# A change to a kernel

A Trainium2 kernel in raw Bass. Each change is traced through the code before it is run; then its result is given, and at the end why.

## The inputs

From the reference program:

~~~python
D_MODEL = 1024
BATCH = 1
SEQ = 256
DEPTH = 2
DEC_BATCH = 8
DEC_SEQ = 8
PAST_LEN = 2048
PAGE_SIZE = 128
HEAD_DIM = 64
N_HEADS = 8
N_KV_HEADS = 2
GROUP = N_HEADS // N_KV_HEADS
ATTN_DIM = N_HEADS * HEAD_DIM
KV_DIM = N_KV_HEADS * HEAD_DIM
WINDOW = 128
ATTN_SCALE = HEAD_DIM ** -0.5
CONV_DIM = 256
CONV_WIDTH = 3
N_MEM = 256
MEM_HEADS = 4
MEM_DIM = MEM_HEADS * HEAD_DIM
N_BRANCH = 3
IN_DIM = ATTN_DIM + 2 * KV_DIM + 3 * CONV_DIM + MEM_DIM + N_BRANCH * D_MODEL
D_FF = 2816
N_EXPERTS = 8
TOP_K = 2
N_DENSE = (DEPTH + 1) // 2
N_MOE = DEPTH // 2
ALPHA = (2 * DEPTH) ** 0.25
BETA = (8 * DEPTH) ** -0.25
LN_EPS = 1e-5
kernel_name = "hybrid_swa_sink_shortconv_memxattn_moe_deepnorm_step"
~~~

The reference program's inputs, by name, type and shape:

~~~text
x_prompt: float32 [1, 256, 1024]
x_sample: float32 [8, 8, 1024]
mem_prompt: float32 [1, 256, 1024]
cache_win_k: float32 [2, 8, 128, 2, 64]
cache_win_v: float32 [2, 8, 128, 2, 64]
cache_conv: float32 [2, 8, 2, 256]
cache_mem_k: float32 [2, 8, 256, 4, 64]
cache_mem_v: float32 [2, 8, 256, 4, 64]
w_in: float32 [2, 1024, 4864]
conv_w: float32 [2, 3, 256]
sink: float32 [2, 8]
p_attn: float32 [2, 512, 1024]
p_conv: float32 [2, 256, 1024]
p_mem: float32 [2, 256, 1024]
w_o: float32 [2, 1024, 1024]
w_mem_k: float32 [2, 1024, 256]
w_mem_v: float32 [2, 1024, 256]
ln1_g: float32 [2, 1024]
ln1_b: float32 [2, 1024]
ln2_g: float32 [2, 1024]
ln2_b: float32 [2, 1024]
ffn_w_gate: float32 [1, 1024, 2816]
ffn_w_up: float32 [1, 1024, 2816]
ffn_w_down: float32 [1, 2816, 1024]
router_w: float32 [1, 1024, 8]
router_b: float32 [1, 8]
exp_w_gate: float32 [1, 8, 1024, 2816]
exp_w_up: float32 [1, 8, 1024, 2816]
exp_w_down: float32 [1, 8, 2816, 1024]
~~~

## The kernel

This version passes the check below. Parts that the changes do not touch are left out, as marked.

~~~python
from contextlib import ExitStack
import concourse.bass as bass
from concourse import mybir
F32 = mybir.dt.float32
F32R = mybir.dt.float32r
BF16 = mybir.dt.bfloat16
I32 = mybir.dt.int32
U32 = mybir.dt.uint32
ALU = mybir.AluOpType
ACT = mybir.ActivationFunctionType
AX = mybir.AxisListType.X
P = 128
D = 1024
KD = D // P
# ... lines 15 to 18 left out
T = NP + NS
HD = 64
NEG = -1.0e30
SCALE = HD ** -0.5
ALPHA = 4 ** 0.25
# ... lines 24 to 29 stand in the diff
UNIT = 2048
RING = 6
HI_RING = 3
HALVES = (slice(0, UNIT // 2), slice(UNIT // 2, UNIT))
RING_MOE = 11
AHEAD = HI_RING - 1
# ... lines 36 to 40 left out
          + [3840 + 256 * i for i in range(4)]
          + [1792 + 256 * i for i in range(4)])
def layer_units(l):
    z = [("z", l, i) for i in range(19)]
# ... lines 45 to 51 stand in the diff
UNIT_OF = {u: n for n, u in enumerate(STREAM)}
HIDDEN = [(512 * h, min(512, FF - 512 * h)) for h in range(6)]
def matrix_units(kind, first, halves):
    units = []
    for h in range(first, first + halves):
        at, width = HIDDEN[h]
        units += [(kind, at, width, k, UNIT // width) for k in range(0, KD, UNIT // width)]
# ... lines 59 to 70 left out
MOE_FIRST = RING_MOE - 3
# ... lines 72 to 108 left out
def beside_units():
    after = {0: [], 1: [("event", "memk", 0, 0)], 3: []}
# ... lines 111 to 118 left out
    order = {"pv": 0, "event": 1, "scores": 2}
    for w in after:
        after[w].sort(key=lambda x: 3 if x[0] == "event" and x[1] != "probs" else order[x[0]])
# ... lines 122 to 127 left out
for _u in layer_units(0):
# ... lines 129 to 134 left out
    else:
        OUTS += [("wo", 2 * _u[2]), ("wo", 2 * _u[2] + 1)]
OUT_NO = {o: n for n, o in enumerate(OUTS)}
OUT_SIGNAL, _mid = {}, 0
for _k, _u in enumerate(layer_units(0)):
    _n = {"z": 2, "wo": 2, "pattn": 4, "pconv": KD, "pmem": KD}[_u[0]]
    for _m in range(_n):
        _mid += _m < _n - 1
        OUT_SIGNAL[OUTS[len(OUT_SIGNAL)]] = (_k, _m == _n - 1, _mid)
# ... lines 144 to 149 stand in the diff
        end = nc.sbuf_usable_end
        place = {"at": base}
        def at(name, shape, dt, offset):
            words = 1
            for s in shape[1:]:
                words *= s
            assert offset + 4 * words <= end, (name, offset + 4 * words - end)
            return nc.alloc_sbuf_tensor_at(name, shape, dt, offset=offset)
        def take(name, shape, dt=F32):
# ... lines 159 to 164 left out
        def sem(name):
            return ctx.enter_context(nc.semaphore(name))
        ring_at = place["at"]
        raw = [at(f"raw{s}", [P, UNIT], F32, ring_at + 4 * UNIT * s) for s in range(RING)]
        low = [at(f"low{s}", [P, UNIT], F32R, ring_at + 4 * UNIT * s) for s in range(RING)]
        place["at"] = ring_at + 4 * UNIT * RING
        high = [take(f"high{s}", [P, UNIT], F32R) for s in range(HI_RING)]
# ... lines 172 to 175 left out
        mean_of = take("mean_of", [P, P])
# ... lines 177 to 183 left out
        eps = take("eps", [P, 1])
        std_at = place["at"]
        std = take("std", [P, T])
# ... lines 187 to 198 left out
        mix_at = place["at"]
        gate = take("gate", [P, KD, T])
        sq_dense = at("sq_dense", [P, KD, T], F32, mix_at)
# ... lines 202 to 227 left out
        xstage = at("xstage", [P, 3, D], F32, mix_at)
        mstage = at("mstage", [P, 2, D], F32, mix_at + 12288)
        mTh = at("mTh", [P, KD, NP], F32R, oah_at)
        mTl = at("mTl", [P, KD, NP], F32R, oah_at + 8192)
        mtok = at("mtok", [P, 2, 2, 256], F32, mix_at + 36864)
        vstage = at("vstage", [76, P], F32, mix_at + 40960)
        hTh = at("hTh", [P, 22, T], F32R, mix_at)
# ... lines 235 to 240 stand in the diff
        xsam = take("xsam", [P, D], F32R)
        xel = take("xel", [P, KD, 2 * P], F32R)
        acc = take("acc", [P, 3, D])
# ... lines 244 to 246 left out
        ygh = take("ygh", [P, 2, D], F32R)
# ... lines 248 to 285 left out
        raw_moe = raw + [at(f"raw{s}", [P, UNIT], F32, ext_at + 4 * UNIT * (s - RING))
                         for s in range(RING, RING_MOE)]
        gain = at("gain", [P, D], F32, ring_at + 4 * UNIT)
        shift = at("shift", [P, D], F32, ring_at + 4 * UNIT + 4 * D)
        low_moe = low + [at(f"low{s}", [P, UNIT], F32R, ext_at + 4 * UNIT * (s - RING))
                         for s in range(RING, RING_MOE)]
        ps = ctx.enter_context(nc.psum_tensor("ps", [P, 8, 512], F32))
# ... lines 293 to 298 stand in the diff
        unit_done = sem("unit_done")
        zeroed = sem("zeroed")
        ld_x = [sem(f"ld_x{t}") for t in range(3)]
# ... lines 302 to 333 left out
        ld_memk = sem("ld_memk")
        ld_memv = sem("ld_memv")
        ld_wink = sem("ld_wink")
# ... lines 337 to 343 stand in the diff
        std_done = sem("std_done")
        rstd_done = sem("rstd_done")
        normed = sem("normed")
# ... lines 347 to 351 left out
        ff_h = sem("ff_h")
        ff_hi = sem("ff_hi")
        ff_lo = sem("ff_lo")
        down_mm = sem("down_mm")
# ... lines 356 to 400 left out
        START = [(bank, k % 3, 4 * (k // 3)) for k, bank in enumerate((2, 3, 4, 5, 6, 7))]
# ... lines 402 to 411 left out
        def attention_out(j):
# ... lines 413 to 422 left out
            if kind == "smem":
                for a in range(2):
                    for p in range(2):
                        h = slice(64 * a, 64 * a + 64)
                        src = ps[h, 3, 128 * p:128 * p + 128].rearrange("p (b c) -> p b c", c=32)[
# ... lines 428 to 436 left out
        def unit_source(u):
# ... lines 438 to 444 left out
            if kind == "pconv":
                return A["p_conv"][l].rearrange("(k p) n -> p k n", p=P)
            if kind == "pmem":
                return A["p_mem"][l].rearrange("(k p) n -> p k n", p=P)
            if kind == "wo":
                return A["w_o"][l].rearrange("(k p) n -> p k n", p=P)[:, :, 256 * i:256 * i + 256]
            if kind == "fg":
                return A["ffn_w_gate"][0].rearrange("(k p) n -> p k n", p=P)[:, :, 256 * i:256 * i + 256]
# ... lines 453 to 459 stand in the diff
        def _(sp):
            for t in range(2):
                sp.dma_start(xstage[:, t, :], A["x_prompt"][0, 128 * t:128 * t + 128, :]).then_inc(ld_x[t], 16)
            sp.dma_start(xstage[0:64, 2, :], A["x_sample"].rearrange("b t d -> (b t) d")).then_inc(ld_x[2], 16)
            for h in range(2):
                ks = slice(4 * h, 4 * h + 4)
                sp.dma_start(tiled(raw[0], 256)[:, ks], unit_source(STREAM[0])[:, ks]).then_inc(ld_first[h], 16)
            for n, u in enumerate(STREAM):
                if n == 0:
                    continue
                if n == 1:
                    for t in range(2):
                        sp.dma_start(mstage[:, t, :], A["mem_prompt"][0, 128 * t:128 * t + 128, :]).then_inc(ld_mem, 16)
                s = n % RING
                if n >= RING:
                    sp.wait_ge(unit_done, n - RING + 1)
                if u[0] == "pattn":
                    rows = A["p_attn"][u[1]].rearrange("(a g d) n -> a d g n", a=2, g=4)
                    for a in range(2):
                        sp.dma_start(tiled(raw[s], 512)[64 * a:64 * a + 64],
# ... lines 480 to 486 stand in the diff
                unit = EXPERT[m % NX]
                s = (m + MOE_FIRST) % RING_MOE
                if unit[0] == "d":
                    i = unit[1]
                    src = A["exp_w_down"][0][expert(e), 256 * i:256 * i + 256, :]
                    sp.dma_start(tiled(raw_moe[s], D), src.rearrange("o (k p) n -> p (o k) n", p=P)).then_inc(ld[s], 16)
                    return
                kind, at, width, k, nk = unit
                src = A["exp_w_gate" if kind == "g" else "exp_w_up"][0][expert(e), P * k:P * (k + nk), at:at + width]
                sp.dma_start(tiled(raw_moe[s], width), src.rearrange("o (k p) n -> p (o k) n", p=P)).then_inc(ld[s], 16)
            def pair_of_experts(step):
                experts = [(step * 2 + i) % NE for i in range(3)]
                for m in range(2, NPAIR + 2):
                    sp.wait_ge(unit_done, step * NPAIR + (N_DENSE - RING_MOE + m + 1))
                    expert_unit(experts[m // NX], m)
            sp.wait_ge(pv_mm, 2 * NJ)
            sp.wait_ge(tr_mm, 2 * N_EVENTS)
            for m in range(2):
                expert_unit(0, m)
            sp.wait_ge(unit_done, N_DENSE)
            sp.wait_ge(dma_mid, 16 * (8 + 20 * 2))
            for step in range(PAIRS - 1):
                pair_of_experts(step)
            sp.wait_ge(rt_total, 1)
# ... lines 511 to 513 left out
            sp.wait_ge(unit_done, total * NPAIR + (N_DENSE - RING_MOE + 5))
            for buf, name in ((gain, "ln2_g"), (shift, "ln2_b")):
                sp.dma_start(buf[:, :], A[name][1:2, :].to_broadcast([P, D])).then_inc(ld_gb, 16)
            for t, (t0, tn) in enumerate(TILES):
                sp.wait_ge(fin_cp, t + 1)
                dst = (O["y_prompt"][0, t0:t0 + tn, :] if t < 2
                       else O["y_sample"].rearrange("b t d -> (b t) d"))
                sp.dma_start(dst, yout[0:tn, t, :]).then_inc(dma_y, 16)
            sp.wait_ge(dma_y, 16 * 3)
        @block.gpsimd
        def _(pool):
            steps = [0]
            def link(ins):
                steps[0] += 1
                ins.then_inc(pchain, 1)
                pool.wait_ge(pchain, steps[0])
# ... lines 530 to 532 left out
            pool.memset(mean_of[:, :], 1.0 / D).then_inc(const, 1)
# ... lines 534 to 538 left out
            pool.memset(eps[:, :], EPS).then_inc(const, 1)
# ... lines 540 to 543 left out
            for i, name in enumerate(("ln1_g", "ln1_b", "ln2_g", "ln2_b")):
                pool.dma_start(vstage[16 * i:16 * i + 16, :],
                               A[name].rearrange("l (k p) -> (l k) p", p=P)).then_inc(ld_vec, 16)
            pool.dma_start(vstage[64:76, :], A["conv_w"].rearrange("l w (k p) -> (l w k) p", p=P)).then_inc(ld_vec, 16)
# ... lines 548 to 555 left out
            pool.wait_ge(ld[UNIT_OF[MEM_UNITS[-1]]], 16)
            load_mem_k(0, 0)
            load_mem_v(0, 0)
            for l in range(2):
                pool.dma_start(sink_p[:, l, :], A["sink"][l:l + 1, :].to_broadcast([P, 8])).then_inc(ld_const, 16)
                for kv in range(2):
                    for b in range(4):
                        pool.dma_start(
                            sink_s[32 * b:32 * b + 32, l, kv:kv + 1],
                            A["sink"][l, 4 * kv:4 * kv + 4].unsqueeze(1).to_broadcast([4, 8]).unsqueeze(2)
                        ).then_inc(ld_const, 16)
            for i, (buf, name) in enumerate(((mtok, "mem_k_prompt"), (mv, "mem_v_prompt"))):
                for l in range(2):
                    pool.wait_ge(mem_cp, 2 * i + l + 1)
# ... lines 570 to 579 stand in the diff
                if l == 0:
                    for c in range(2):
                        for name, out in (("cache_win_k", "win_k_sample"), ("cache_win_v", "win_v_sample")):
                            pool.dma_start(O[out][c, :, 0:P - TS].rearrange("b j h d -> b (j h d)"),
                                           A[name][c, :, TS:P].rearrange("b j h d -> b (j h d)")).then_inc(dma_out, 16)
# ... lines 585 to 587 left out
                pool.dma_start(wstage[:, :, :], A["cache_win_k"][l].rearrange("b j h d -> j b (h d)")).then_inc(ld_wink, 16)
# ... lines 589 to 591 left out
                pool.dma_start(win_v[:, :, :], A["cache_win_v"][l].rearrange("b j h d -> j b (h d)")).then_inc(ld_winv, 16)
# ... lines 593 to 600 left out
                pool.dma_start(O["conv_prompt"][l, 0], uout[0:2, :]).then_inc(dma_mid, 16)
                pool.dma_start(O["conv_sample"][l].rearrange("b r c -> (b r) c"), uout[2:18, :]).then_inc(dma_mid, 16)
                if l == 0:
                    pool.wait_ge(tr_mm, e0 + EVENT_NO[("wink", 0, 0)] + 1)
# ... lines 605 to 610 stand in the diff
            pool.dma_start(rb[:, :], A["router_b"][0:1, :].rearrange("o e -> e o")).then_inc(ld_const, 16)
            link(pool.memset(ones[:, :], 1.0))
            link(pool.memset(slot[:, :, :].bitcast(F32), 0.0))
            link(pool.memset(ygh[:, :, :].bitcast(F32), 0.0))
# ... lines 615 to 624 left out
        def _(act):
            def hi(n):
                if n >= N_DENSE:
                    hi_moe(0, n - N_DENSE)
                    return
# ... lines 630 to 636 stand in the diff
                act.wait_ge(unit_done, step * NPAIR + (N_DENSE + m - HI_RING + 1))
                act.activation(high[(N_DENSE + m) % HI_RING][:, :], raw_moe[s][:, :], ACT.Copy).then_inc(hi_done, 1)
            def start_part(k):
                act.wait_ge(start_tr, k + 1)
                bank, t, f = START[k]
                t0, tn = TILES[t]
                src = ps[:, bank, :].rearrange("p (f t) -> p f t", t=P)[:, :, 0:tn]
                act.activation((xh if k < X_STARTS else mTh)[:, f:f + 4, t0:t0 + tn], src, ACT.Copy).then_inc(start_hi, 1)
            for h, done in ((0, first_hi), (1, hi_done)):
# ... lines 646 to 648 left out
                act.activation(high[0][:, HALVES[h]], raw[0][:, HALVES[h]], ACT.Copy).then_inc(done, 1)
            hi(1)
            act.wait_ge(const, CONSTS)
            def memory():
                for k in range(X_STARTS, len(START)):
                    start_part(k)
                for n, u in enumerate(MEM_UNITS):
                    hi(UNIT_OF[u] + AHEAD)
                    if n in (1, 2):
                        l = n - 1
                        act.wait_ge(mkT_tr, l + 1)
                        act.activation(mkT[:, l, :, :], ps[:, 4 + l, :].rearrange("p (a m) -> p a m", m=256),
                                       ACT.Copy).then_inc(mkT_cp, 1)
            def event_copy(l, e):
                kind, g, r = e
                act.wait_ge(tr_mm, l * N_EVENTS + EVENT_NO[e] + 1)
                if kind == "memk":
                    act.activation(mem_kT[:, 2 * r:2 * r + 2, :, :],
                                   ps_tr[:, :, :].rearrange("p b (a m) -> p b a m", m=256), ACT.Copy).then_inc(tr_cp, 1)
                elif kind == "kvtok":
# ... lines 669 to 672 left out
                    act.activation(uext[:, :, NP + 2:].rearrange("p f (b t) -> p f b t", t=TS + 2)[:, :, :, 0:2],
                                   ps_tr[:, 0, 384:416].rearrange("p (f b r) -> p f b r", f=2, r=2),
                                   ACT.Copy).then_inc(tr_cp, 1)
# ... lines 676 to 693 left out
            def exps(l, j):
# ... lines 695 to 703 left out
                for g in range(n):
                    src, scale = (sc, 1.0) if win else (ps_sc, SCALE)
                    last = act.activation(sc[:, g, 0:w], src[:, g, 0:w], ACT.Exp, bias=small[:, 8 + g:9 + g],
                                          scale=scale, accum_out=small[:, 16 + g:17 + g])
# ... lines 708 to 715 left out
            def z_copy(l, f):
                n = l * len(OUTS) + OUT_NO[("z", f)]
                wait_out(act, l, ("z", f))
                src = ps[:, n % 3, 0:T]
# ... lines 720 to 730 left out
                elif f < 2:
# ... lines 732 to 734 left out
                    for a in range(2):
                        h = slice(64 * a, 64 * a + 64)
                        last = act.activation(qm_diag[h, p, :, (2 * p + a) * 8:(2 * p + a) * 8 + 8],
                                              src[h, NP:T].rearrange("p (b t) -> p b t", t=8), ACT.Copy)
                else:
                    g = (f - 14) % 8
                    if f >= 22:
                        act.wait_ge(merge_done, l * len(MERGES)
# ... lines 743 to 758 stand in the diff
                    out, done = (xh, xh_done) if split else (x, x_done)
                    act.activation(out[:, f, :], sq[:, f, :], ACT.Identity, scale=g, bias=b).then_inc(done, 1)
            def mixer(l):
                units = layer_units(l)
                for i, u in enumerate(units):
                    n = UNIT_OF[u]
                    hi(n + AHEAD)
                    if u[0] == "z":
                        z_copy(l, 2 * u[2])
                        z_copy(l, 2 * u[2] + 1)
                        if u[2] == 7:
                            act.wait_ge(conv_done, l + 1)
                            act.activation(och[:, :, :], hbc[:, 4:6, :], ACT.Copy).then_inc(och_done, 1)
# ... lines 772 to 778 left out
                        else:
                            exps(l, work[1])
                    if u[0] == "pattn":
# ... lines 782 to 787 stand in the diff
                for half in range(2):
                    hi(UNIT_OF[("fg" if half == 0 else "fu", 0, i)] + AHEAD)
                    if half == 0 and i >= 1:
                        act.wait_ge(ff_h, i)
                        act.activation(hTh[:, 2 * i - 2:2 * i, :], hfull[:, (i - 1) % 2, :, :], ACT.Copy).then_inc(ff_hi, 1)
                    if half == 1:
                        act.wait_ge(unit_done, UNIT_OF[("fg", 0, i)] + 1)
                        if i >= 2:
                            act.wait_ge(ff_h, i - 1)
# ... lines 797 to 804 stand in the diff
            def xtok_hi(k):
                t, half = k % 3, slice(512 * (k // 3), 512 * (k // 3) + 512)
                act.wait_ge(xt_mm, k + 1)
                if t < 2:
                    act.activation(xtokh[:, t, half], ps[:, XT_BANK[k], :], ACT.Copy).then_inc(xt_hi, 1)
                else:
                    act.activation(xsam[:, half], ps[:, XT_BANK[k], :], ACT.Copy).then_inc(xt_hi, 1)
            def gathered(first, c, bank=7):
                act.wait_ge(gath_mm, first + (c + 1))
                act.activation(xeh[:, 2 * c:2 * c + 2, :], ps[:, bank, :].rearrange("p (f s) -> p f s", s=2 * P),
                               ACT.Copy).then_inc(xe_hi, 1)
            def hidden_hi(at, h):
                tiles = HIDDEN[h][1] // P
                act.wait_ge(e_tr, at + (h + 1))
                act.activation(heh[:, HID_TILE[h]:HID_TILE[h] + tiles, :],
                               ps[:, 6, 0:P * tiles].rearrange("p (f s) -> p f s", s=P), ACT.Copy).then_inc(e_hi, 1)
            act.wait_ge(rt_mm, 1)
            act.wait_ge(ld_const, CONST_LOADS + 32)
            act.activation(logitT[:, :], ps[0:NE, 0, 0:T], ACT.Identity, bias=rb[:, 0:1]).then_inc(rt_bias, 1)
# ... lines 824 to 827 left out
            def residual(k):
                half = slice(512 * (k // 3), 512 * (k // 3) + 512)
                act.wait_ge(xt_lo, k + 1)
                act.activation(acc[:, k % 3, half], ps[:, XT_BANK[k], :], ACT.Copy, scale=ALPHA).then_inc(acc_cp, 1)
# ... lines 832 to 838 left out
            act.activation(row_f[:, 2:3], eps[:, 0:1], ACT.Copy).then_inc(e_silu, 1)
            def pair_of_experts(step):
                act.activation(row_f[:, 3:4], eps[:, 0:1], ACT.Silu)
                for m in range(NPAIR):
# ... lines 843 to 852 left out
                    if n == NX - 1:
                        act.wait_ge(unit_done, step * NPAIR + (N_DENSE + m + 1))
                        act.wait_ge(slot_cp, step * 3 + 3)
                        act.activation(ygh[:, j, :], ps[:, 0:2, :].rearrange("p b n -> p (b n)"), ACT.Copy,
                                       scale=gs[:, j:j + 1]).then_inc(y_hi, 1)
# ... lines 858 to 864 left out
            def total_of(t):
                act.wait_ge(acc_done, 2 * t + 2)
                act.activation(yout[:, t, :], acc[:, t, :], ACT.Copy, accum_out=stat[:, t, 0:1]).then_inc(sum_done, 1)
            def deviation(t):
# ... lines 869 to 872 left out
                act.activation(stat[:, t, 3:4], stat[:, t, 2:3], ACT.Sqrt, scale=1.0 / D, bias=eps[:, 0:1]).then_inc(sdev_done, 1)
# ... lines 874 to 880 left out
        def _(dve):
            links = [0]
            def link(ins):
                links[0] += 1
                ins.then_inc(chain, 1)
                dve.wait_ge(chain, links[0])
            def lo_moe(step, m):
                s = (m + MOE_FIRST) % RING_MOE
                dve.wait_ge(hi_done, step * NPAIR + (N_DENSE + m + 1))
                dve.tensor_tensor(low_moe[s][:, :], raw_moe[s][:, :],
                                  high[(N_DENSE + m) % HI_RING][:, :].bitcast(F32), ALU.subtract).then_inc(lo_done, 1)
            def lo(n):
                if n >= N_DENSE:
# ... lines 894 to 901 stand in the diff
                src = ps[:, bank, :].rearrange("p (f t) -> p f t", t=P)[:, :, 0:tn]
                high_part, low_part = (xh, xl) if k < X_STARTS else (mTh, mTl)
                dve.wait_ge(start_hi, k + 1)
                dve.tensor_tensor(low_part[:, f:f + 4, t0:t0 + tn], src,
                                  high_part[:, f:f + 4, t0:t0 + tn].bitcast(F32), ALU.subtract).then_inc(start_lo, 1)
            for h, (before_it, done) in enumerate(((first_hi, first_lo), (hi_done, lo_done))):
# ... lines 908 to 910 left out
                dve.tensor_tensor(low[0][:, HALVES[h]], raw[0][:, HALVES[h]],
                                  high[0][:, HALVES[h]].bitcast(F32), ALU.subtract).then_inc(done, 1)
            lo(1)
            def memory():
                for k in range(X_STARTS, len(START)):
                    start_part(k)
                for n, u in enumerate(MEM_UNITS):
                    lo(UNIT_OF[u] + AHEAD)
                    dve.wait_ge(unit_done, UNIT_OF[u] + 1)
# ... lines 920 to 930 left out
            for bg in range(2):
                first, last_key = row_f[:, 2:3], row_f[:, 3:4]
# ... lines 933 to 989 left out
            def conv(l):
# ... lines 991 to 1006 left out
                dve.tensor_tensor(c_gate[:, :, :], c_gate[:, :, :], b_gate, ALU.mult).then_inc(conv_done, 1)
# ... lines 1008 to 1012 left out
            def merge(l, kind, f):
                n = l * len(OUTS) + OUT_NO[(kind, f)]
                wait_out(dve, l, (kind, f))
                if kind == "pconv":
                    dve.scalar_tensor_tensor(merged[:, f, :], gate[:, f, :], 1.0, ps[:, n % 3, 0:T],
                                             ALU.add, ALU.mult).then_inc(merge_done, 1)
                else:
                    link(dve.scalar_tensor_tensor(gate[:, f, :], gate[:, f, :], 1.0, ps[:, n % 3, 0:T], ALU.add, ALU.mult))
                    dve.tensor_tensor(merged[:, f, :], merged[:, f, :], gate[:, f, :], ALU.add).then_inc(merge_done, 1)
            def merged_lo(l, f):
# ... lines 1023 to 1043 stand in the diff
                        dve.wait_ge(xh_done, KD * L + f)
                        dve.tensor_tensor(xl[:, f - 1, :], x[:, f - 1, :], xh[:, f - 1, :].bitcast(F32),
                                          ALU.subtract).then_inc(xl_done, 1)
                    if vec is not None and f < KD:
                        dve.wait_ge(normed, KD * L + f + 1)
                        dve.tensor_scalar(x[:, f, :], sq[:, f, :], vecs[:, vec + f:vec + f + 1],
                                          vecs[:, vec + 16 + f:vec + 17 + f], ALU.mult, ALU.add).then_inc(x_new, 1)
            def mixer(l):
                pending = None
                for i, u in enumerate(layer_units(l)):
# ... lines 1054 to 1072 left out
                    if u == ("z", l, 8):
                        dve.wait_ge(och_done, l + 1)
                        dve.tensor_tensor(ocl[:, :, :], hbc[:, 4:6, :], och[:, :, :].bitcast(F32), ALU.subtract).then_inc(ocl_done, 1)
# ... lines 1076 to 1081 left out
                    for work in SLOTS.get(i, ()):
                        if work[0] == "pv":
                            o_low(l, work[1])
                        elif work[0] == "scores":
# ... lines 1086 to 1091 stand in the diff
            layer_norm(0, 0)
            def ffn_low(i):
                dve.wait_ge(ff_hi, i + 1)
                dve.tensor_tensor(hTl[:, 2 * i:2 * i + 2, :], hfull[:, i % 2, :, :],
                                  hTh[:, 2 * i:2 * i + 2, :].bitcast(F32), ALU.subtract).then_inc(ff_lo, 1)
            for i in range(NBLK):
                lo(UNIT_OF[("fg", 0, i)] + AHEAD)
                if i >= 1:
                    ffn_low(i - 1)
                lo(UNIT_OF[("fu", 0, i)] + AHEAD)
                dve.wait_ge(ff_silu, i + 1)
                dve.wait_ge(unit_done, UNIT_OF[("fu", 0, i)] + 1)
                if i >= 2:
                    dve.wait_ge(ff_lo, i - 1)
# ... lines 1106 to 1119 stand in the diff
            dve.wait_ge(x_done, KD)
            dve.memset(pos[:, :, :], 1.0e6)
            dve.memset(gates[:, :, :], 0.0)
            def xtok_lo(k):
                t, half = k % 3, slice(512 * (k // 3), 512 * (k // 3) + 512)
                dve.wait_ge(xt_hi, k + 1)
                if t < 2:
                    dve.tensor_tensor(xtokl[:, t, half], ps[:, XT_BANK[k], :], xtokh[:, t, half].bitcast(F32),
                                      ALU.subtract).then_inc(xt_lo, 1)
                else:
                    dve.tensor_tensor(xsam[64:128, half], ps[64:128, XT_BANK[k], :], xsam[64:128, half].bitcast(F32),
                                      ALU.subtract).then_inc(xt_lo, 1)
# ... lines 1132 to 1136 left out
            dve.tensor_tensor(pair[:, :, 0:1], top[:, :, 1:2], top[:, :, 0:1], ALU.subtract).then_inc(rt_diff, 1)
# ... lines 1138 to 1251 left out
            def centre(t):
                dve.wait_ge(mean_done, t + 1)
                dve.scalar_tensor_tensor(yout[:, t, :], acc[:, t, :], stat[:, t, 1:2], gain[:, :], ALU.add, ALU.mult
                                         ).then_inc(fin_g, 1)
# ... lines 1256 to 1276 left out
        def _(pe):
            def product(out, wh, wl, ah, al, first, last):
                pe.matmul(out, wh, ah, start=first, stop=False)
                pe.matmul(out, wl, ah, start=False, stop=False)
                return pe.matmul(out, wh, al, start=False, stop=last)
# ... lines 1282 to 1284 left out
            def start_part(k):
                bank, t, f0 = START[k]
# ... lines 1287 to 1296 left out
            def memory():
# ... lines 1298 to 1301 left out
                for n, u in enumerate(MEM_UNITS):
                    wh, wl = weights(UNIT_OF[u])
# ... lines 1304 to 1441 left out
            def free_bank(l, q):
# ... lines 1443 to 1445 left out
                if kind == "z":
                    pe.wait_ge(z_cp, l * 38 + f + 1)
                elif kind == "wo":
# ... lines 1449 to 1454 stand in the diff
                    if n == 0:
                        pe.wait_ge(first_lo, 1)
                        wh, wl = high[0], low[0]
                    else:
                        wh, wl = weights(n)
                    if u[0] in ("z", "wo"):
# ... lines 1461 to 1474 left out
                    if side_by_side:
                        qs = [OUT_NO[tile] for tile in tiles]
                        for k in range(KD):
                            if n == 0 and k % 4 == 0:
                                pe.wait_ge(start_lo, 3 * (k // 4) + 3)
                            if n == 0 and k == KD // 2:
                                pe.wait_ge(lo_done, 1)
# ... lines 1482 to 1493 left out
                    for m, tile in enumerate(() if side_by_side else tiles):
                        q = OUT_NO[tile]
                        free_bank(l, q)
                        for k in range(kn):
                            c = slice(width * k + 128 * m, width * k + 128 * m + 128)
                            last = product(ps[:, (l * len(OUTS) + q) % 3, 0:T], wh[:, c], wl[:, c],
# ... lines 1500 to 1505 stand in the diff
                    for work in SLOTS.get(i, ()):
                        if work[0] == "pv":
                            values(l, work[1])
                        elif work[0] == "event":
# ... lines 1510 to 1533 stand in the diff
                    wh, wl = weights(n)
                    if i >= 2 and half == 0:
                        pe.wait_ge(ff_h, i - 1)
                    order = [(m, k) for m in range(2) for k in range(KD)]
                    if i == 0 and half == 0:
                        order.sort(key=lambda mk: mk[1])
                    for m, k in order:
                        if i == 0 and half == 0 and m == 0:
                            pe.wait_ge(xl_done, k + 1)
                        c = slice(256 * k + 128 * m, 256 * k + 128 * m + 128)
# ... lines 1544 to 1566 stand in the diff
                last = pe.matmul(ps[0:NE, 0, 0:T], rw[:, k, :], x[:, k, :], start=k == 0, stop=k == KD - 1)
            last.then_inc(rt_mm, 1)
            def turn(bank, cols, columns, tn, eye):
                last = pe.transpose(ps[0:tn, bank, cols], columns, eye)
                if tn < P:
                    last = pe.matmul(ps[tn:P, bank, cols], columns, eye, start=True, stop=True)
# ... lines 1573 to 1596 left out
            def gather(c, bank=7):
                for f in range(2):
                    cols = slice(P * (2 * c + f), P * (2 * c + f) + P)
# ... lines 1600 to 1628 left out
            def pair_of_experts(step):
                for m in range(NPAIR):
# ... lines 1631 to 1634 left out
                    wh, wl = high[(N_DENSE + m) % HI_RING], low_moe[(m + MOE_FIRST) % RING_MOE]
# ... lines 1636 to 1649 left out
                    else:
                        kind, col, width, k0, nk = unit
# ... lines 1652 to 1731 left out
def kernel(**inputs):
# ... lines 1733 to 1737 left out
    arrays, A, O = {}, {}, {}
    for name in _INS:
        a = _np.ascontiguousarray(inputs[name])
        arrays[f"in_{name}_dram"] = a
        A[name] = nc.dram_tensor(f"in_{name}_dram", a.shape, _mybir.dt.from_np(a.dtype), kind="ExternalInput").ap()
    for name, shape in _OUTS:
        O[name] = nc.dram_tensor(f"out_{name}_dram", shape, _mybir.dt.float32, kind="ExternalOutput").ap()
# ... lines 1745 to 1747 left out
~~~

## The check

Each version is built for the chip and then run in the instruction-level simulator with its race detector on. The run must end, and the outputs must be finite and agree with the reference within bounds. A version can fail by a data race, a semaphore race, a deadlock, NaN or inf, wrong values, a read of memory that it has not written, or a refusal by the build. The simulator fills memory that was never written with NaN and refuses most reads of bytes that still belong to an earlier tile.

## Change 1, to the kernel above

~~~diff
--- before.py
+++ after.py
@@ -24,6 +24,9 @@
 EPS = 1e-5
 FF = 2816
 NBLK = FF // 256
+KF = FF // P
+DOWN_K = ((0, 8), (8, 16), (16, KF))
+NDOWN = 4 * len(DOWN_K)
 NE = 8
 ROUNDS = 3
 PAIRS = NE // 2
@@ -45,7 +48,7 @@
     return (z[0:11] + [("pconv", l, 0)] + z[11:15] + [("pmem", l, 0)] + z[15:19]
             + [("pattn", l, i) for i in range(2)] + [("wo", l, i) for i in range(4)])
 def ffn_units():
-    return [(k, 0, i) for i in range(NBLK) for k in ("fg", "fu")] + [("fd", 0, i) for i in range(NBLK)]
+    return [(k, 0, i) for i in range(NBLK) for k in ("fg", "fu")] + [("fd", 0, i) for i in range(NDOWN)]
 MEM_UNITS = [(k, l, 0) for k in ("mk", "mv") for l in range(2)]
 STREAM = layer_units(0)[:1] + MEM_UNITS + layer_units(0)[1:] + ffn_units() + layer_units(1)
 N_DENSE = len(STREAM)
@@ -144,6 +147,9 @@
 OUT_MIDS = _mid
 MERGES = [o for o in OUTS if o[0] in ("pconv", "pmem", "pattn")]
 MERGE_NO = {o: n for n, o in enumerate(MERGES)}
+def columns(n):
+    kind, _, i = STREAM[n]
+    return slice(0, 256 * (DOWN_K[i % 3][1] - DOWN_K[i % 3][0]) if kind == "fd" else UNIT)
 def build_trunk(nc, A, O):
     with ExitStack() as ctx:
         base = (nc.sbuf_base + 63) // 64 * 64
@@ -235,6 +241,10 @@
         hTl = at("hTl", [P, 22, T], F32R, mix_at + 4 * 22 * T)
         silu = at("silu", [P, 2, 2, T], F32, mix_at + 8 * 22 * T)
         hfull = at("hfull", [P, 2, 2, T], F32, mix_at + 8 * 22 * T + 16 * T)
+        stats_at = (mix_at + 4 * KD * T, mix_at + 8 * 22 * T)
+        stats = [at(f"stats{i}", [P, 7, T], F32, stats_at[i]) for i in range(2)]
+        S1, S2, SQ, SHIFT, MU = 0, 1, 2, 4, 5
+        MUSQ = 6
         place["at"] = scratch_at
         xtokh = take("xtokh", [P, 2, D], F32R)
         xtokl = take("xtokl", [P, 2, D], F32R)
@@ -293,6 +303,7 @@
         ps_sc = ps[:, 4:6, :].rearrange("p b (s w) -> p (b s) w", w=256)
         ps_tr = ps[:, 6:8, :]
         MEAN, VAR = 4, 5
+        DOWN_BANK = (4, 5, 6, 7, 0, 1, 2, 3)
         ld = [sem(f"loaded{s}") for s in range(RING_MOE)]
         hi_done = sem("hi_done")
         lo_done = sem("lo_done")
@@ -337,7 +348,15 @@
         ld_winv = sem("ld_winv")
         ld_conv = sem("ld_conv")
         resid = sem("resid")
+        first_mm = sem("first_mm")
+        first_cp = sem("first_cp")
+        shifted = sem("shifted")
+        ahead = sem("ahead")
+        summed = sem("summed")
+        sq_summed = sem("sq_summed")
         mean_mm = sem("mean_mm")
+        mean_cp = sem("mean_cp")
+        var_done = sem("var_done")
         centered = sem("centered")
         squared = sem("squared")
         var_mm = sem("var_mm")
@@ -453,7 +472,8 @@
             if kind == "fu":
                 return A["ffn_w_up"][0].rearrange("(k p) n -> p k n", p=P)[:, :, 256 * i:256 * i + 256]
             assert kind == "fd"
-            return A["ffn_w_down"][0][256 * i:256 * i + 256, :].rearrange("(k p) n -> p k n", p=P)
+            k0, k1 = DOWN_K[i % 3]
+            return A["ffn_w_down"][0][P * k0:P * k1, 256 * (i // 3):256 * (i // 3) + 256].rearrange("(k p) n -> p k n", p=P)
         def tiled(buf, width):
             return buf[:, :].rearrange("p (k n) -> p k n", n=width)
         @block.sync
@@ -480,7 +500,7 @@
                                      rows[a, :, :, 512 * u[2]:512 * u[2] + 512]).then_inc(ld[s], 16)
                 else:
                     src = unit_source(u)
-                    sp.dma_start(tiled(raw[s], src.shape[2]), src).then_inc(ld[s], 16)
+                    sp.dma_start(tiled(raw[s], src.shape[2])[:, 0:src.shape[1]], src).then_inc(ld[s], 16)
             def expert(e):
                 return slice(e, e + 1) if isinstance(e, int) else bass.ds(e, 1)
             def expert_unit(e, m):
@@ -570,10 +590,30 @@
                     for t in range(2):
                         pool.dma_start(O[name][l, 0, 128 * t:128 * t + 128].rearrange("m h d -> m (h d)"),
                                        buf[:, l, t, :]).then_inc(dma_mid, 16)
+            def sums(L):
+                st = stats[L % 2]
+                for f in range(1, KD - 1):
+                    if f == 1:
+                        pool.wait_ge(shifted, 2 * L + 2)
+                    else:
+                        pool.wait_ge(resid, KD * L + f + 1)
+                        pool.wait_ge(summed, 6 * L + f - 1)
+                        pool.wait_ge(sq_summed, 6 * L + f - 1)
+                    pool.tensor_tensor(st[:, S1, :], x[:, 0, :] if f == 1 else st[:, S1, :], x[:, f, :], ALU.add
+                                       ).then_inc(summed, 1)
+                    pool.wait_ge(squared, KD * L + f + 1)
+                    pool.tensor_tensor(st[:, S2, :], st[:, SQ if f == 1 else S2, :], st[:, SQ + f % 2, :], ALU.add
+                                       ).then_inc(sq_summed, 1)
+            def centre(L):
+                pool.wait_ge(mean_cp, L + 1)
+                for f in range(KD):
+                    pool.tensor_tensor(x[:, f, :], x[:, f, :], stats[L % 2][:, MU, :], ALU.subtract).then_inc(centered, 1)
             for l in range(2):
                 e0, j0 = l * N_EVENTS, l * NJ
                 if l == 1:
-                    pool.wait_ge(unit_done, UNIT_OF[("fd", 0, NBLK - 1)] + 1)
+                    sums(1)
+                    centre(1)
+                    pool.wait_ge(unit_done, UNIT_OF[("fd", 0, NDOWN - 1)] + 1)
                     pool.memset(qm_diag[:, :, :, :], 0.0).then_inc(zeroed, 1)
                     pool.memset(uext[:, :, :], 0.0).then_inc(zeroed, 1)
                 pool.dma_start(ustage[:, :], A["cache_conv"][l].rearrange("b r c -> (b r) c")).then_inc(ld_conv, 16)
@@ -605,6 +645,8 @@
                     load_mem_k(1, 0)
                     pool.wait_ge(pv_mm, j0 + 4)
                     load_mem_v(1, 0)
+                sums(2 * l)
+                centre(2 * l)
                 pool.wait_ge(dma_mid, 16 * (8 + 20 * (l + 1)))
             pool.wait_ge(unit_done, N_DENSE)
             pool.dma_start(rw[:, :, :], A["router_w"][0].rearrange("(k p) e -> p k e", p=P)).then_inc(ld_const, 16)
@@ -630,7 +672,7 @@
                 act.wait_ge(ld[n % RING], LD_VALUE[n])
                 if n >= HI_RING:
                     act.wait_ge(unit_done, n - HI_RING + 1)
-                act.activation(high[n % HI_RING][:, :], raw[n % RING][:, :], ACT.Copy).then_inc(hi_done, 1)
+                act.activation(high[n % HI_RING][:, columns(n)], raw[n % RING][:, columns(n)], ACT.Copy).then_inc(hi_done, 1)
             def hi_moe(step, m):
                 s = (m + MOE_FIRST) % RING_MOE
                 act.wait_ge(ld[s], step * LDX_STEP + (LD_BASE[s] + 16 * (m // RING_MOE + 1)))
@@ -743,16 +785,25 @@
                                     + MERGE_NO[("pconv" if f < 30 else "pmem", g)] + 1)
                     last = act.activation(gate[:, g, :], src, ACT.Tanh, scale=0.5)
                 last.then_inc(z_cp, 1)
+            def first_mean(L):
+                act.wait_ge(first_mm, L + 1)
+                act.activation(stats[L % 2][:, SHIFT, :], ps[:, MEAN, 0:T], ACT.Copy, scale=4.0).then_inc(first_cp, 1)
+            def square(L, f):
+                if f < 2:
+                    act.wait_ge(shifted, 2 * L + f + 1)
+                else:
+                    act.wait_ge(resid, KD * L + f + 1)
+                    act.wait_ge(sq_summed, 6 * L + max(f - 2, 1))
+                act.activation(stats[L % 2][:, SQ + f % 2, :], x[:, f, :], ACT.Square).then_inc(squared, 1)
             def layer_norm(L, split, vec):
                 sq = sq_dense
                 if L in (0, 2):
                     act.wait_ge(dma_mid, 16 * (8 + 20 * (L // 2 + 1)))
                 act.activation(row_f[:, 2:3], eps[:, 0:1], ACT.Sqrt)
-                for f in range(KD):
-                    act.wait_ge(centered, KD * L + f + 1)
-                    act.activation(sq[:, f, :], x[:, f, :], ACT.Square).then_inc(squared, 1)
-                act.wait_ge(var_mm, KD * L + KD)
-                act.activation(std[:, :], ps[:, VAR, 0:T], ACT.Sqrt, bias=eps[:, 0:1]).then_inc(std_done, 1)
+                square(L, KD - 2)
+                square(L, KD - 1)
+                act.wait_ge(var_done, L + 1)
+                act.activation(std[:, :], std[:, :], ACT.Sqrt, bias=eps[:, 0:1]).then_inc(std_done, 1)
                 for f in range(KD):
                     act.wait_ge(normed, KD * L + f + 1)
                     g, b = vecs[:, vec + f:vec + f + 1], vecs[:, vec + 16 + f:vec + 17 + f]
@@ -782,6 +833,11 @@
                         for f in range(4 * u[2], 4 * u[2] + 4):
                             act.wait_ge(merge_done, l * len(MERGES) + MERGE_NO[("pattn", f)] + 1)
                             act.activation(xh[:, f, :], merged[:, f, :], ACT.Copy, scale=0.5).then_inc(mh_done, 1)
+                    if u[0] == "wo" and u[2] >= 1:
+                        if u[2] == 1:
+                            first_mean(2 * l)
+                        square(2 * l, 2 * u[2] - 2)
+                        square(2 * l, 2 * u[2] - 1)
             mixer(0)
             layer_norm(0, True, 0)
             for i in range(NBLK):
@@ -797,8 +853,13 @@
                         act.activation(silu[:, i % 2, :, :], ps[:, 4 * (i % 2):4 * (i % 2) + 2, 0:T], ACT.Silu).then_inc(ff_silu, 1)
             act.wait_ge(ff_h, NBLK)
             act.activation(hTh[:, 2 * NBLK - 2:2 * NBLK, :], hfull[:, (NBLK - 1) % 2, :, :], ACT.Copy).then_inc(ff_hi, 1)
-            for i in range(NBLK):
+            for i in range(NDOWN):
                 hi(UNIT_OF[("fd", 0, i)] + AHEAD)
+                if i >= 3 and i % 3 == 0:
+                    if i == 3:
+                        first_mean(1)
+                    square(1, 2 * (i // 3) - 2)
+                    square(1, 2 * (i // 3) - 1)
             layer_norm(1, True, 32)
             mixer(1)
             layer_norm(2, False, 8)
@@ -894,8 +955,9 @@
                     lo_moe(0, n - N_DENSE)
                     return
                 dve.wait_ge(hi_done, n + 1)
-                dve.tensor_tensor(low[n % RING][:, :], raw[n % RING][:, :],
-                                  high[n % HI_RING][:, :].bitcast(F32), ALU.subtract).then_inc(lo_done, 1)
+                cols = columns(n)
+                dve.tensor_tensor(low[n % RING][:, cols], raw[n % RING][:, cols],
+                                  high[n % HI_RING][:, cols].bitcast(F32), ALU.subtract).then_inc(lo_done, 1)
             def start_part(k):
                 bank, t, f = START[k]
                 t0, tn = TILES[t]
@@ -1023,21 +1085,38 @@
                 dve.wait_ge(mh_done, KD * l + f + 1)
                 dve.scalar_tensor_tensor(xl[:, f, :], merged[:, f, :], 0.5, xh[:, f, :].bitcast(F32),
                                          ALU.mult, ALU.subtract).then_inc(ml_done, 1)
+            def shift_first(L):
+                dve.wait_ge(first_cp, L + 1)
+                for f in range(2):
+                    dve.tensor_tensor(x[:, f, :], x[:, f, :], stats[L % 2][:, SHIFT, :], ALU.subtract).then_inc(shifted, 1)
+            def shift_ahead(L, f):
+                dve.scalar_tensor_tensor(x[:, f, :], x[:, f, :], ALPHA, stats[L % 2][:, SHIFT, :], ALU.mult, ALU.subtract
+                                         ).then_inc(ahead, 1)
+            def add_out(L, f, out):
+                if f < 2:
+                    dve.scalar_tensor_tensor(x[:, f, :], x[:, f, :], ALPHA, out, ALU.mult, ALU.add).then_inc(resid, 1)
+                else:
+                    dve.wait_ge(ahead, 6 * L + f - 1)
+                    dve.tensor_tensor(x[:, f, :], x[:, f, :], out, ALU.add).then_inc(resid, 1)
             def residual(l, f):
                 n = l * len(OUTS) + OUT_NO[("wo", f)]
                 wait_out(dve, l, ("wo", f))
-                dve.scalar_tensor_tensor(x[:, f, :], x[:, f, :], ALPHA, ps[:, n % 3, 0:T],
-                                         ALU.mult, ALU.add).then_inc(resid, 1)
+                add_out(2 * l, f, ps[:, n % 3, 0:T])
             def layer_norm(L, vec):
                 dve.wait_ge(mean_mm, L + 1)
-                for f in range(KD):
-                    dve.tensor_tensor(x[:, f, :], x[:, f, :], ps[:, MEAN, 0:T], ALU.subtract).then_inc(centered, 1)
+                st = stats[L % 2]
+                dve.tensor_copy(st[:, MU, :], ps[:, MEAN, 0:T]).then_inc(mean_cp, 1)
+                dve.wait_ge(mean_cp, L + 1)
+                link(dve.tensor_tensor(st[:, MUSQ, :], st[:, MU, :], st[:, MU, :], ALU.mult))
+                dve.wait_ge(var_mm, L + 1)
+                dve.tensor_tensor(std[:, :], ps[:, VAR, 0:T], st[:, MUSQ, :], ALU.subtract).then_inc(var_done, 1)
                 dve.wait_ge(std_done, L + 1)
                 dve.reciprocal(std[:, :], std[:, :]).then_inc(rstd_done, 1)
                 dve.wait_ge(rstd_done, L + 1)
                 sq = sq_dense
                 for f in range(KD + 1):
                     if f < KD:
+                        dve.wait_ge(centered, KD * L + f + 1)
                         dve.tensor_tensor(sq[:, f, :], x[:, f, :], std[:, :], ALU.mult).then_inc(normed, 1)
                     if vec is not None and f >= 1:
                         dve.wait_ge(x_new, KD * L + f)
@@ -1086,6 +1165,11 @@
                             scores(l, work[1])
                             pending = work[1]
                     if u[0] == "wo":
+                        if u[2] == 1:
+                            shift_first(2 * l)
+                        if u[2] >= 1:
+                            shift_ahead(2 * l, 2 * u[2])
+                            shift_ahead(2 * l, 2 * u[2] + 1)
                         residual(l, 2 * u[2])
                         residual(l, 2 * u[2] + 1)
             mixer(0)
@@ -1106,14 +1190,19 @@
                 dve.tensor_tensor(hfull[:, i % 2, :, :], silu[:, i % 2, :, :],
                                   ps[:, 4 * (i % 2) + 2:4 * (i % 2) + 4, 0:T], ALU.mult).then_inc(ff_h, 1)
             ffn_low(NBLK - 1)
-            for i in range(NBLK):
+            for i in range(NDOWN):
                 lo(UNIT_OF[("fd", 0, i)] + AHEAD)
-            for k, f in enumerate((4, 5, 6, 7, 0, 1, 2, 3)):
-                if k < KD - 1:
-                    dve.wait_ge(down_mm, k + 1)
-                else:
-                    dve.wait_ge(unit_done, UNIT_OF[("fd", 0, NBLK - 1)] + 1)
-                dve.scalar_tensor_tensor(x[:, f, :], x[:, f, :], ALPHA, ps[:, f, 0:T], ALU.mult, ALU.add).then_inc(resid, 1)
+                p, part = divmod(i, 3)
+                if part == 0 and p >= 1:
+                    if p == 1:
+                        shift_first(1)
+                    shift_ahead(1, 2 * p)
+                    shift_ahead(1, 2 * p + 1)
+                if part == 2:
+                    dve.wait_ge(down_mm, p + 1)
+                    add_out(1, 2 * p, ps[:, DOWN_BANK[2 * p], 0:T])
+                    dve.wait_ge(unit_done, UNIT_OF[("fd", 0, i)] + 1)
+                    add_out(1, 2 * p + 1, ps[:, DOWN_BANK[2 * p + 1], 0:T])
             layer_norm(1, 32)
             mixer(1)
             layer_norm(2, None)
@@ -1449,6 +1538,23 @@
                     pe.wait_ge(resid, 16 * l + f + 1)
                 else:
                     pe.wait_ge(merge_done, l * len(MERGES) + MERGE_NO[(kind, f)] + 1)
+            def mean_tile(bank, tile, first, last):
+                return pe.matmul(ps[:, bank, 0:T], mean_of[:, :], tile, start=first, stop=last)
+            def first_mean(L):
+                pe.wait_ge(resid, KD * L + 2)
+                for f in range(2):
+                    last = mean_tile(MEAN, x[:, f, :], f == 0, f == 1)
+                last.then_inc(first_mm, 1)
+            def layer_norm(L):
+                st, f = stats[L % 2], KD - 1
+                pe.wait_ge(summed, 6 * L + 6)
+                mean_tile(MEAN, st[:, S1, :], True, False)
+                pe.wait_ge(sq_summed, 6 * L + 6)
+                mean_tile(VAR, st[:, S2, :], True, False)
+                pe.wait_ge(resid, KD * L + KD)
+                mean_tile(MEAN, x[:, f, :], False, True).then_inc(mean_mm, 1)
+                pe.wait_ge(squared, KD * L + KD)
+                mean_tile(VAR, st[:, SQ + f % 2, :], False, True).then_inc(var_mm, 1)
             def mixer(l):
                 for i, u in enumerate(layer_units(l)):
                     n = UNIT_OF[u]
@@ -1500,6 +1606,8 @@
                                            ah[:, k, :], al[:, k, :], k == 0, k == kn - 1)
                         if m < len(tiles) - 1:
                             last.then_inc(out_mm, 1)
+                        if m == 0 and u == ("wo", l, 1):
+                            first_mean(2 * l)
                     last.then_inc(unit_done, 1)
                     if n == 0:
                         memory()
@@ -1510,24 +1618,9 @@
                             event(l, work[1:])
                         else:
                             scores(l, work[1])
-            def mean_tile(f, first, last):
-                return pe.matmul(ps[:, MEAN, 0:T], mean_of[:, :], x[:, f, :], start=first, stop=last)
-            def variance(L):
-                sq = sq_dense
-                for f in range(KD):
-                    pe.wait_ge(squared, KD * L + f + 1)
-                    pe.matmul(ps[:, VAR, 0:T], mean_of[:, :], sq[:, f, :], start=f == 0, stop=f == KD - 1
-                              ).then_inc(var_mm, 1)
-            def layer_norm(L, order):
-                for k, f in enumerate(order):
-                    pe.wait_ge(resid, KD * L + k + 1)
-                    last = mean_tile(f, k == 0, k == KD - 1)
-                last.then_inc(mean_mm, 1)
-                variance(L)
-            DOWN = (4, 5, 6, 7, 0, 1, 2, 3)
             pe.wait_ge(const, CONSTS)
             mixer(0)
-            layer_norm(0, range(KD))
+            layer_norm(0)
             for i in range(NBLK):
                 for half, kind in enumerate(("fg", "fu")):
                     n = UNIT_OF[(kind, 0, i)]
@@ -1544,23 +1637,26 @@
                         last = product(ps[:, 4 * (i % 2) + 2 * half + m, 0:T], wh[:, c], wl[:, c],
                                        xh[:, k, :], xl[:, k, :], k == 0, k == KD - 1)
                     last.then_inc(unit_done, 1)
-            for i in range(NBLK):
+            for i in range(NDOWN):
                 n = UNIT_OF[("fd", 0, i)]
                 wh, wl = weights(n)
-                pe.wait_ge(ff_lo, i + 1)
-                for k in range(2):
-                    for f in DOWN:
-                        if i == 0 and k == 0 and f in (4, 0):
-                            pe.wait_ge(ff_h, NBLK - 1 if f == 4 else NBLK)
-                        c = slice(D * k + 128 * f, D * k + 128 * f + 128)
-                        last = product(ps[:, f, 0:T], wh[:, c], wl[:, c], hTh[:, 2 * i + k, :], hTl[:, 2 * i + k, :],
-                                       i == 0 and k == 0, i == NBLK - 1 and k == 1)
-                        if i == NBLK - 1 and k == 1 and f != DOWN[-1]:
-                            last.then_inc(down_mm, 1)
+                p, (k0, k1) = i // 3, DOWN_K[i % 3]
+                pe.wait_ge(ff_lo, k1 // 2)
+                if i % 3 == 0 and p in (0, 2):
+                    pe.wait_ge(ff_h, NBLK - 1 if p == 0 else NBLK)
+                for f in (2 * p, 2 * p + 1):
+                    for k in range(k0, k1):
+                        c = slice(256 * (k - k0) + 128 * (f % 2), 256 * (k - k0) + 128 * (f % 2) + 128)
+                        last = product(ps[:, DOWN_BANK[f], 0:T], wh[:, c], wl[:, c], hTh[:, k, :], hTl[:, k, :],
+                                       k == 0, k == KF - 1)
+                    if f % 2 == 0 and k1 == KF:
+                        last.then_inc(down_mm, 1)
+                    if i == 3 and f % 2 == 0:
+                        first_mean(1)
                 last.then_inc(unit_done, 1)
-            layer_norm(1, DOWN)
+            layer_norm(1)
             mixer(1)
-            layer_norm(2, range(KD))
+            layer_norm(2)
             pe.wait_ge(ld_const, CONST_LOADS + 32)
             for k in range(KD):
                 pe.wait_ge(x_done, k + 1)
~~~

### Trace

1. Hunks in order.
- Constants: `KF`=22, `DOWN_K`, `NDOWN`=12; "fd" units go from 11 to 12, so `N_DENSE` goes from 91 to 92. `columns(n)` is new.
- SBUF: `stats[0]` and `stats[1]`, [P,7,T], alias the mix region. PSUM: `DOWN_BANK`.
- Semaphores: `first_mm`, `first_cp`, `shifted`, `ahead`, `summed`, `sq_summed`, `mean_cp`, `var_done`.
- SP: "fd" source becomes column panels; the destination is cut to `src.shape[1]`.
- Pool: `sums`, `centre`; the layer-1 memsets come after them.
- ACT: `first_mean`, `square`; Sqrt in place on `std`.
- DVE: `shift_first`, `shift_ahead`, `add_out`; the variance becomes E[x²] minus mean².
- PE: `first_mean`, a short `layer_norm`, down projection by panels.

2. Panels. Is every row and column covered once? For i=0, 1, 2, k covers 0-8, 8-16, 16-22 and columns 0-256; i=11 gives k 16-22 and columns 768-1024. Widths are 2048, 2048 and 1536, matching `columns(n)`. PE's largest slice in a third part ends at 256*5+256=1536. No unwritten column is read. `start` at k==0 and `stop` at k==21 bracket each bank's group. This closes.

3. Ring arithmetic with `N_DENSE`=92. Expert units number 11+11+11=33 per expert, so a pair has 66, divisible by 3 and by 11; the `high` index `(N_DENSE + m) % HI_RING` therefore stays continuous over steps. m=0 and 1 use raw slots 8 and 9, outside the dense ring; later ones follow `sp.wait_ge(unit_done, N_DENSE)`. `LD_VALUE` and `LD_BASE` are left out.

4. Down banks. The last FFN blocks use banks 4-7 (i=9) and 0-3 (i=10). p=0 waits for `ff_h` 10 and uses 4, 5; p=1 uses 6, 7; p=2 waits for 11 and uses 0, 1. `first_mean(1)` rewrites bank 4 at i=3 after `pe.wait_ge(resid, KD * L + 2)`, value 10, reached when DVE has read banks 4 and 5. Bank 6's group is open then, but the Trainium skill's PSUM page confines a clearing matmul to its own bank. This closes.

5. Does the down loop deadlock? At i=3 PE needs resid 10, which DVE gives at i=2 after `lo(fd4)`; ACT gives `hi(fd4)` at its i=2, before blocking. ACT at i=3 does `hi(fd5)`, then waits for `first_mm` 2, then for `shifted` 3 and 4, from DVE at i=3 after `lo(fd5)`. ACT at i=6 waits for resid 11 and 12, given by DVE at i=5, whose `lo(fd7)` needs ACT's i=5 work only. No cycle. In the mixer, wo 0 gives resid 2, PE sends `first_mm` within wo 1, and ACT and DVE follow. Whether a "wo" unit can be `side_by_side`, which would skip the new call, is in omitted lines.

6. Space and aliases. T=320, so one stats buffer is 8960 bytes. `stats[1]` covers mix_at+56320 to 65280, within silu and hfull, which end at 66560. Its first write, SHIFT, lands on hfull slot 0, last read by `ffn_low(10)`. PE waited for `ff_lo` 22//2=11 at i=2, before `first_mm`. Ordered. `stats[0]` starts at mix_at+10240, right behind gate; the mixer buffers there are left out.

7. Running sums, L=0. Pool f=1 adds x[0] and x[1], and SQ rows 2 and 3; f=6 ends with both counters at 6. The square ring: `square(0,2)` rewrites row 2 after `sq_summed` 1, `square(0,4)` after 2, `square(0,7)` after 5, when f=5 has read row 3. PE adds tile 7 itself. The row ring is safe and the sums hold 8 tiles.

8. Values. `mean_of` is 1/1024, two tiles hold 256 rows, and `scale=4.0` gives their mean. All eight tiles end as ALPHA*x + out - SHIFT, and layer norm cancels a common shift. Correct in arithmetic.

9. Who may still read x when `centre` writes it? For L=0, PE runs `pe.wait_ge(summed, 6 * L + 6)`, `pe.wait_ge(sq_summed, 6 * L + 6)`, `pe.wait_ge(resid, KD * L + KD)`, then `mean_tile(MEAN, x[:, f, :], False, True).then_inc(mean_mm, 1)`. Only after this does it wait for `squared` 8. DVE waits for `mean_mm` 1, copies, and raises `mean_cp`. Pool waits for `mean_cp` 1 and subtracts in place from x[0] to x[7].
- x[6]: Pool's f=6 trip waited for `squared` 7, so `square(0,6)` is finished.
- x[7]: the reader is ACT's `square(0, 7)`, which waits for resid 8 and `sq_summed` 5, reads x[:, 7] and raises `squared` to 8.

10. Does anything order that read before Pool's write? Pool's highest `squared` wait is 7. `sq_summed` 6 needs only `squared` 7. `mean_mm` needs resid 8, not `squared` 8. DVE adds no `squared` wait before `mean_cp`. The opposite order is not made either: ACT's square never waits for `mean_cp` or `centered`. ACT and Pool are independent engines; the skill's architecture page says they synchronize only through semaphores. The access pair on x[:, 7, :] is therefore unordered, at L=0, and again at L=1 and L=2. The removed code had Pool's role on DVE and ACT squaring after `centered`, so this hazard is new.

11. Might timing hide it? Seven Pool subtractions precede tile 7's, and the square normally finishes far earlier, so values would probably be right. That is a schedule, not an order.

12. The layer-1 memsets. `centre(1)` does not wait for `var_mm`, so Pool can reach `pool.memset(qm_diag...)` while PE still reads SQ+1 or DVE reads MUSQ in `stats[1]`. `unit_done` of the last fd unit does not cover those reads. Whether the bytes overlap depends on omitted offsets, so this remains only possible.

13. `std`: DVE writes it after `var_mm`, which follows `squared` 8, which follows ACT's `dma_mid` wait; ACT's Sqrt follows `var_done`, and DVE's reciprocal follows `std_done`. Ordered.

14. Ranking: the unordered read by ACT and write by Pool of x[:, 7, :] at L=0 comes first and exists on every schedule. The `stats[1]` overlap is a later possibility. Deadlock, values and space show no fault in the printed lines. The forecast is a data race report in the first layer norm; the remaining chance is a detector that weighs actual timing.

Verdict before the run: it fails with a data race (chance of passing: 14 in 100).

### Result

The version failed with a data race.

~~~text
RaceCondition: Single-core race (core 0)
WRITE(x_64) without proper synchronization with prior op READ(x_64) which is Activation instruction #191, but this WRITE is only synchronized with Activation instructions through #190.
Prior Instruction I-1927 : ACT Activation wait:S[sq_summed]>=5 out=[dt.float32@stats0_121_set+960:[[2240, 128], [1, 320]]] in=[dt.float32@x_64_set+2240:[[2560, 128], [1, 320]], 0, 1, 0] func=ActivationFunctionType.Square  update:S[squared]++1
Current Instruction I-1393 :  PL TensorTensor out=[dt.float32@x_64_set+2240:[[2560, 128], [1, 320]]] in=[dt.float32@x_64_set+2240:[[2560, 128], [1, 320]], dt.float32@stats0_121_set+1600:[[2240, 128], [1, 320]]] op=AluOpType.subtract  update:S[centered]++1
~~~

## Trying a fix

Steps 9 and 10 found it: the prior read is `square(0, 7)` at `sq_summed` 5; the current write is Pool's `centre(0)`. Waiting for `var_done` supplies the order and covers step 12's `stats[1]` readers; a `centered` wait covers Pool's own MU reads before later DMAs.

~~~diff
--- before.py
+++ after.py
@@ -608,4 +608,6 @@
                 pool.wait_ge(mean_cp, L + 1)
                 for f in range(KD):
+                    if f == KD - 1:
+                        pool.wait_ge(var_done, L + 1)
                     pool.tensor_tensor(x[:, f, :], x[:, f, :], stats[L % 2][:, MU, :], ALU.subtract).then_inc(centered, 1)
             for l in range(2):
@@ -614,4 +616,5 @@
                     sums(1)
                     centre(1)
+                    pool.wait_ge(centered, 2 * KD)
                     pool.wait_ge(unit_done, UNIT_OF[("fd", 0, NDOWN - 1)] + 1)
                     pool.memset(qm_diag[:, :, :, :], 0.0).then_inc(zeroed, 1)
~~~

`var_done` L+1 follows `var_mm`, which follows `squared` 8L+8, so every square of tile 7 precedes Pool's write. No cycle arises: DVE raises `var_done` before it waits for `centered`. Pool's 16 own increments satisfy the second wait. Space is unchanged. The remaining risk is an alias of the stats buffers with left-out mixer buffers, or a later fault that the first one hid. Chance of passing: 84 in 100.

The patched version passed the check.

The run confirms that the patched version passes; it was not run on a chip. The patch cures the fault at every L, with more order than the pair needs: a wait for `squared` 8L+8 in the same place would do. Tile 7's subtraction gives up its overlap with PE's last VAR matmul and DVE's variance. The `centered` wait guesses at left-out offsets, and no run tested it alone.

## Why change 1 failed

The deciding rule comes from the Trainium skill's architecture page: the engines run in parallel and synchronize only through semaphores. Before the change, ACT's `act.wait_ge(centered, KD * L + f + 1)` put each square after the subtraction of its tile.

Without an order, a chip could square a tile already partly centred and spoil the variance. Seven subtractions come before that of tile 7, but they do not order it after ACT's read.

The trace in hindsight. Steps 9 and 10 decided it, and they hold. Step 11's timing estimate is a guess; the detector reported the missing order regardless.

Step 12's doubt is closed in the patched version: `var_done` follows `var_mm` and DVE's read of `MUSQ`, and Pool now waits for it before it reaches the layer-1 memsets. Whether the bytes overlap stays open, since the offsets are left out, and no run showed a conflict there.

Steps 3, 5 and 6 left `LD_VALUE`, `LD_BASE`, `side_by_side` and the mixer buffers behind `stats[0]` to omitted lines. The patched version shares them unchanged, and it passed.

To carry over. When an in-place update moves to another engine and statistics are read before it instead of after, list each reader of every tile and check the last tile separately: a wait chain through the mean does not cover the reader that squares for the variance.
